# A change to a kernel

A Trainium2 kernel in Tile for eight cores. Each change is traced through the code before it is run; then its result is given, and at the end why.

## The inputs

From the reference program:

~~~python
D_MODEL = 1024
BATCH = 1
SEQ = 512
DEPTH = 2
CHUNK = 64
Q_BLOCK = 128
EPS = 1e-6
ML_HEADS = 4
ML_HD = 256
ML_W = ML_HEADS * ML_HD
ML_CONV = 4
GLA_HEADS = 4
GLA_DK = 64
GLA_DV = 128
GLA_WK = GLA_HEADS * GLA_DK
GLA_W = GLA_HEADS * GLA_DV
GLA_RANK = 16
GLA_TAU = 16.0
DSA_HEADS = 4
DSA_HD = 128
DSA_W = DSA_HEADS * DSA_HD
IDX_HEADS = 8
IDX_DIM = 64
TOPK_MAX = 256
REL_BUCKETS = 32
REL_MAX_DIST = 128
D_MIX = ML_W + GLA_W + DSA_W
COLUMN_LAYOUT = (
    ('ml_q', ML_W), ('ml_k', ML_W), ('ml_v', ML_W), ('ml_o', ML_W), ('ml_z', ML_W),
    ('ml_i', ML_HEADS), ('ml_f', ML_HEADS),
    ('gla_q', GLA_WK), ('gla_k', GLA_WK), ('gla_v', GLA_W), ('gla_a', GLA_RANK), ('gla_r', GLA_W),
    ('dsa_q', DSA_W), ('dsa_k', DSA_W), ('dsa_v', DSA_W), ('dsa_z', DSA_W),
    ('idx_q', IDX_HEADS * IDX_DIM), ('idx_k', IDX_DIM), ('idx_w', IDX_HEADS),
)
N_IN = sum(width for _, width in COLUMN_LAYOUT)
kernel_name = 'hybrid_mlstm_gla_dsa_block'
def setup_float32(seed: int = 0) -> dict:
    key = jax.random.key(0)
    ks = jax.random.split(key, 16)
    f32 = jnp.float32
    def nrm(k, shape, scale):
        return jax.random.normal(k, shape, f32) * scale
    x = nrm(ks[0], (BATCH, SEQ, D_MODEL), 1.0)
    norm_g = 1.0 + nrm(ks[1], (DEPTH, D_MODEL), 0.02)
    w_in = nrm(ks[2], (DEPTH, D_MODEL, N_IN), D_MODEL ** -0.5)
    ml_conv_w = nrm(ks[3], (DEPTH, ML_CONV, 2 * ML_W), ML_CONV ** -0.5)
    ml_conv_b = nrm(ks[4], (DEPTH, 2 * ML_W), 0.02)
    ml_b_i = nrm(ks[5], (DEPTH, ML_HEADS), 0.1)
    ml_b_f = jnp.linspace(3.0, 6.0, ML_HEADS, dtype=f32)[None, :] + nrm(ks[6], (DEPTH, ML_HEADS), 0.1)
    ml_norm_g = 1.0 + nrm(ks[7], (DEPTH, ML_W), 0.02)
    gla_w_a = nrm(ks[8], (DEPTH, GLA_RANK, GLA_WK), GLA_RANK ** -0.5)
    gla_b_a = nrm(ks[9], (DEPTH, GLA_WK), 0.02)
    gla_norm_g = 1.0 + nrm(ks[10], (DEPTH, GLA_W), 0.02)
    dsa_q_g = 1.0 + nrm(ks[11], (DEPTH, DSA_HD), 0.02)
    dsa_k_g = 1.0 + nrm(ks[12], (DEPTH, DSA_HD), 0.02)
    w_out = nrm(ks[13], (DEPTH, D_MIX, D_MODEL), D_MIX ** -0.5)
    rel_bias = nrm(ks[14], (REL_BUCKETS, DSA_HEADS), 0.2)
    return {'x': x, 'norm_g': norm_g, 'w_in': w_in, 'ml_conv_w': ml_conv_w, 'ml_conv_b': ml_conv_b,
            'ml_b_i': ml_b_i, 'ml_b_f': ml_b_f, 'ml_norm_g': ml_norm_g, 'gla_w_a': gla_w_a,
            'gla_b_a': gla_b_a, 'gla_norm_g': gla_norm_g, 'dsa_q_g': dsa_q_g, 'dsa_k_g': dsa_k_g,
            'w_out': w_out, 'rel_bias': rel_bias}
def setup_float32(seed=0):
    import zlib
    import numpy as np
    out = dict(_drawn_inputs(seed))
    spreads = {}
    factors = {'ml_conv_b': 7.647,
     'ml_b_i': 64.0,
     'ml_norm_g': 4.67,
     'gla_b_a': 8.0,
     'gla_norm_g': 7.009,
     'dsa_q_g': 8.0,
     'dsa_k_g': 8.0,
     'rel_bias': 19.316}
    for name, (base, spread) in spreads.items():
        noise = np.random.default_rng([zlib.crc32(name.encode()), seed]).standard_normal(out[name].shape)
        drawn = base * np.exp(spread * noise) if base else spread * noise
        out[name] = jnp.asarray(drawn.astype(out[name].dtype))
    for name, factor in factors.items():
        out[name] = (out[name] * factor).astype(out[name].dtype)
    return out
def setup_inputs():
    return {k: jnp.asarray(v).astype(jnp.bfloat16) for k, v in setup_float32(0).items()}
~~~

## The kernel

This version passes the check below. Parts that the changes do not touch are left out, as marked.

~~~python
import math
import numpy as np
import ml_dtypes
from concourse import mybir, bass
from concourse.libnrt import get_dma_mask_from_physical, logical_to_physical_core_id
ACT = mybir.ActivationFunctionType
ALU = mybir.AluOpType
AX = mybir.AxisListType
bf = mybir.dt.bfloat16
f32 = mybir.dt.float32
EPS = 1e-6
G8 = [list(range(8))]
# ... lines 13 to 24 left out
NR = 8
# ... lines 26 to 54 left out
def kernel(tc, ins, outs):
    nc = tc.nc
    V, S, P, T, SY = nc.vector, nc.scalar, nc.gpsimd, nc.tensor, nc.sync
    pid = nc.partition_id()
    hd = pid % 4
# ... lines 60 to 64 left out
    c_rev = nc.inline_tensor(np.ascontiguousarray(np.eye(128, dtype=b16)[::-1]), name="c_rev")
    c_tri = nc.inline_tensor(np.concatenate([tri, (1.0 - tri) * np.float32(1e30)], 1).astype(np.float32), name="c_tri")
    mid = (r <= 63).astype(np.float32)[:, None]
    c_trd = nc.inline_tensor(np.concatenate([tri - mid, mid, 1.0 - mid, np.ones((128, 1), np.float32)], 1).astype(np.float32), name="c_trd")
# ... lines 69 to 75 left out
    c_io = nc.inline_tensor(np.concatenate([np.tile(np.arange(8.0), (128, 1)), np.where(r < 64, -1 / 16, 1 / 16)[:, None], np.where(r < 64, np.log(0.125), 0.0)[:, None]], 1).astype(np.float32), name="c_io")
    with tc.sbuf_pool(name="sb", bufs=1) as sp, tc.psum_pool(name="ps", bufs=1) as pp, tc.tile_pool(name="dr", bufs=1, space=bass.MemoryType.DRAM) as dp:
# ... lines 78 to 86 left out
        def st(shape, dt=f32, name=None, **kw):
            return pools[-1].tile(list(shape), dt, name=name, **kw)
# ... lines 89 to 91 left out
        def local(fn, nm, *a):
            with tc.sbuf_pool(name=nm, bufs=1, reuse_waits="tile") as q:
                pools.append(q)
                fn(*a)
                pools.pop()
        xs = st([128, 4, 1024], bf, "xs", tag="big")
        xv = ins["x"][0].rearrange("(n p) d -> p n d", p=128)
        idb = st([128, 128], bf, "idb")
        S.dma_start(out=idb[:], in_=c_idb[:, :])
        for n in range(4):
            SY.dma_start(out=xs[:, n, :], in_=xv[:, n, :])
# ... lines 103 to 113 left out
        S.dma_start(out=g0[:], in_=ins["norm_g"][0].rearrange("(k p) -> p k", p=128))
        S.dma_start(out=ohs[:], in_=c_oh[:, bass.ds(384 - hd * 128, 640)])
        S.dma_start(out=rbs[:], in_=ins["rel_bias"][:, :])
# ... lines 117 to 120 left out
        trd = st([128, 131], f32, "trd")
# ... lines 122 to 129 left out
        onecol = st([128, 1], bf, "onecol")
        V.memset(onecol[:], 1.0)
# ... lines 132 to 134 left out
        wo = []
        ysA = st([128, 512], bf, "ysA")
        ysB = [st([128, 256], bf, f"ysB{a}") for a in range(2)]
        kvs = st([128, 1024], bf, "kvs")
        P.memset(kvs[:], 0.0)
        scr = dp.tile([2560], bf, name="scr")
        g0f = st([128, 8], f32, "g0f")
        def warm_pe(k, ps=None):
            if ps is None:
                ps = mm()
            for _ in range(k):
                T.matmul(ps[:], lhsT=wz[:, 0:128], rhs=wz[:], start=True, stop=True)
        def rsq(out, in_, n):
            P.tensor_scalar(out, in_, 1.0 / n, EPS, ALU.mult, ALU.add)
            P.tensor_tensor(out=out, in0=out, in1=mhalf[: out.shape[0], : out.shape[1]], op=ALU.pow)
        rs = st([128, 4], f32, "rs")
        hrs = st([128, 4], f32, "hrs")
        rs2 = st([128, 4], f32, "rs2")
        rsh = st([128, 4], f32, "rsh")
        rbc = st([128, 512], f32, "rbc")
        PE = mybir.EngineType.PE
        POOL = mybir.EngineType.Pool
        def rs_vec():
            V.tensor_scalar(hrs[:], rs[:], 0.5, None, ALU.mult)
            V.tensor_tensor(rs2[:], rs[:], rs[:], ALU.mult)
# ... lines 160 to 166 stand in the diff
            r2 = st([128, 2, 4], bf, "rs_hl")
            rb = st([128, 2, 4, 128], bf, "rb_hl")
            V.tensor_copy(r2[:, 0, :], rs[:])
            V.tensor_tensor(r2[:, 1, :], rs[:], r2[:, 0, :], ALU.subtract)
            V.tensor_copy(rb[:], r2[:].unsqueeze(3).to_broadcast([128, 2, 4, 128]))
            return rb
        def rs_spread(ps, rb):
            for n in range(4):
                for a in range(2):
                    T.matmul(ps[:, n * 128:(n + 1) * 128], lhsT=rb[:, a, n, :], rhs=idb[:], start=a == 0, stop=a == 1)
        bsb = st([4, 640], bf, "bsb")
        rev = st([128, 128], bf, "rev")
# ... lines 179 to 185 stand in the diff
        PRE.__enter__()
        wps = ac()
        warm_pe(5, wps)
        def sq(n):
            S.activation(sqj[:], xs[:, n, :], ACT.Square, accum_out=ss[:, n:n + 1])
        pts = [pp.tile([128, 2, 512], bf, name="xt", tag=tg, bufs=nb) for tg, nb in (("mm", 4),) * 4 + (("tp", 2),) * 2 + (("ac", 2),)]
        where = [(0, 0), (0, 1), (1, 0), (2, 0), (3, 0), (4, 0), (5, 0), (6, 0)]
        xt = [pts[a][:, b, :] for a, b in where]
        for n in range(4):
            for k in range(8):
                T.transpose(xt[k][:, n * 128:(n + 1) * 128], xs[:, n, k * 128:(k + 1) * 128], idb[:])
            if n < 3:
                warm_pe(2, wps)
        sq(0)
        sq(1)
        V.tensor_copy(g0f[:], g0[:])
        V.scalar_tensor_tensor(sqd[:], xs[:, 2, :], 1.0, xs[:, 2, :], ALU.mult, ALU.mult, accum_out=ss[:, 2:3])
# ... lines 203 to 211 stand in the diff
        P.memset(W[0][0:1, 0, 0:512], 0.0)
# ... lines 213 to 224 stand in the diff
        def ml_loads(l):
            def ld(nm):
                o, i = load(l, ML[nm], bass.ds(hd * 256 + OFF["ml_" + nm], 256), 256)
                SY.dma_start(out=o, in_=i)
            c = Ctx()
            for nm, col in (("dk", "dsa_k"), ("dv", "dsa_v")):
                o, i = load(l, ML[nm], bass.ds(hd * 128 + OFF[col], 128), 128)
                SY.dma_start(out=o, in_=i)
            c.cw = perm([128, 4, 4], bf, f"cw{l}")
            c.cb = perm([128, 4], bf, f"cb{l}")
            if l == 0:
                SY.dma_start(out=idf[:], in_=c_idf[:, :])
            for m in ("i", "f"):
                o, i = load(l, ML[m], bass.ds(hd + OFF["ml_" + m], 1), 1)
                SY.dma_start(out=o, in_=i)
            ld("z")
            for a in range(2):
                SY.dma_start(out=c.cb[:, 2 * a:2 * a + 2], in_=ins["ml_conv_b"][l][bass.ds(hd * 256 + a * 1024, 256)].rearrange("(d p) -> p d", p=128))
                for d in range(2):
                    SY.dma_start(out=c.cw[:, a * 2 + d, :], in_=ins["ml_conv_w"][l][:, bass.ds(hd * 256 + a * 1024 + d * 128, 128)].rearrange("j p -> p j"))
            c.bif = perm([128, 2], bf, f"bif{l}")
            SY.dma_start(out=c.bif[:, 0:1], in_=ins["ml_b_i"][l:l + 1, bass.ds(hd, 1)].partition_broadcast(128))
            SY.dma_start(out=c.bif[:, 1:2], in_=ins["ml_b_f"][l:l + 1, bass.ds(hd, 1)].partition_broadcast(128))
            ld("k")
            ld("q")
            for nm in ("v", "o"):
                ld(nm)
            c.g = perm([128, 2], bf, f"mlg{l}")
            SY.dma_start(out=c.g[:], in_=ins["ml_norm_g"][l][bass.ds(hd * 256, 256)].rearrange("(d p) -> p d", p=128))
            return c
        def gd_loads(l, c, part):
            def small(o, i):
                SY.dma_start(out=o, in_=i)
            def head(nm, col, n):
                o, i = load(l, GD[nm], bass.ds(hd * n + OFF[col], n), n)
                SY.dma_start(out=o, in_=i)
            if part == 0:
                c.wa = perm([17, 128], bf, f"wa{l}")
                c.small = perm([128, 4], bf, f"gsm{l}")
                c.ikk = sp.tile([128, 8, 128], bf, name=f"ikk{l}", tag=f"ikk{l}")
                o, i = load(l, GD["iw"], slice(OFF["idx_w"], OFF["idx_w"] + 8), 8)
                wv = ins["w_in"][l].rearrange("(k p) c -> p k c", p=128)[:, :, OFF["idx_k"]:OFF["idx_k"] + 64]
                for a in range(2):
                    SY.dma_start(out=c.ikk[:, :, a * 64:(a + 1) * 64], in_=wv)
                o2, i2 = load(l, GD["ga"], slice(OFF["gla_a"], OFF["gla_a"] + 16), 16)
                SY.dma_start(out=o2, in_=i2)
                SY.dma_start(out=o, in_=i)
                for a in range(2):
                    o, i = load(l, a * 256, slice(OFF["idx_q"] + a * 256, OFF["idx_q"] + a * 256 + 256), 256)
                    SY.dma_start(out=o, in_=i)
            elif part == 1:
                head("gv", "gla_v", 128)
                head("gr", "gla_r", 128)
            elif part == 2:
                head("gq", "gla_q", 64)
                head("gk", "gla_k", 64)
            elif part == 5:
                for a in range(2):
                    small(c.wa[0:16, a * 64:(a + 1) * 64], ins["gla_w_a"][l][:, bass.ds(hd * 64, 64)])
                    small(c.wa[16:17, a * 64:(a + 1) * 64], ins["gla_b_a"][l:l + 1, bass.ds(hd * 64, 64)])
            elif part == 6:
                small(c.small[:, 1:2], ins["gla_norm_g"][l][bass.ds(hd * 128, 128)].unsqueeze(1))
                small(c.small[:, 2:3], ins["dsa_q_g"][l].unsqueeze(1))
                small(c.small[:, 3:4], ins["dsa_k_g"][l].unsqueeze(1))
            else:
                nm = "q" if part == 3 else "z"
                o, i = load(l, GD["d" + nm], slice(OFF["dsa_" + nm], OFF["dsa_" + nm] + 512), 512)
                SY.dma_start(out=o, in_=i)
        def wo_loads(l):
            cs = bass.ds(pid * 128, 128)
            w = ins["w_out"][l]
            for a in range(2):
                SY.dma_start(out=wo[-1][:, 8 * a:8 * a + 8, :], in_=w[1024 * a:1024 * a + 1024, cs].rearrange("(k p) c -> p k c", p=128))
        def proj(c, w, ct):
# ... lines 299 to 304 left out
            c.pres[ct] = pre
        def ml1(l, c):
            w = W[l]
            c.pres = {}
# ... lines 309 to 318 left out
            for n in range(4):
# ... lines 320 to 322 left out
                S.activation(jk[:], ps[:, 0:128], ACT.Square, scale=rs[:, n:n + 1], accum_out=ssk[:, n:n + 1])
                S.activation(kf[:, n, :], ps[:, 0:128], ACT.Copy, scale=rs[:, n:n + 1])
                V.tensor_scalar(kvs[:, 512 + n * 128:640 + n * 128], ps[:, 128:256], rs[:, n:n + 1], None, ALU.mult)
# ... lines 326 to 330 left out
            def pb_(n):
# ... lines 332 to 336 left out
                S.activation(tz[:], pb[:, 0:256], ACT.Tanh, scale=hrs[:, n:n + 1])
                V.scalar_tensor_tensor(c.zz[:, n, :], tz[:], 1.0, pb[:, 0:256], ALU.add, ALU.mult)
            pr = ac()
            rs_spread(pr, rb)
            S.activation(rbc[:], pr[:], ACT.Copy)
# ... lines 342 to 347 left out
            S.activation(kvs[:, 0:512], pt[:], ACT.Copy)
            pb_(3)
        def ml2(l, c, send_a):
# ... lines 351 to 394 left out
            def pa_(n):
                pa = mm()
# ... lines 397 to 426 left out
            def gate2():
# ... lines 428 to 434 left out
                V.tensor_tensor(c.Md[:], Mb[:], mskf.unsqueeze(1).to_broadcast([128, 4, 128]), ALU.add)
# ... lines 436 to 438 left out
                V.tensor_reduce(Mc[:], mx[:], AX.X, ALU.add)
                V.tensor_tensor(Mc[:], Mc[:], Fs[:], ALU.add)
                c.fl = st([128, 4], f32, "fl")
                S.activation(c.fl[:], Mc[:], ACT.Exp, scale=-1.0)
# ... lines 443 to 460 left out
            with tc.manual_schedule(engines={mybir.EngineType.DVE, mybir.EngineType.Activation}):
                ml_tail(c, w, send_a)
        def ml_e(c):
            c.E = []
            for i in range(4):
                n = 512 - 128 * i
                E = st([128, n], f32, f"E{i}", tag=f"E{i}")
                S.activation(E[:, 0:128], c.Md[:, i, :], ACT.Exp, scale=-1.0, bias=c.a[:, i:i + 1])
                if i < 3:
                    S.activation(E[:, 128:], c.Mf[:, 128 * (i + 1):], ACT.Exp, scale=-1.0, bias=c.a[:, i:i + 1])
                c.E.append(E)
            c.Wt = []
        def ml_qk(c, i):
# ... lines 474 to 479 left out
            c.Wt.append(wt)
# ... lines 481 to 488 left out
        def ml_tail(c, w, send_a):
            w4, den, ssr, t2, yb, fl, nd = c.w4, c.den, c.ssr, c.t2, c.yb, c.fl, c.nd
            def pa_mm(pa, n, ks):
                for k in ks:
                    T.matmul(pa[:], lhsT=Xn(k, n), rhs=w[:, k, 512:1024], start=k == 0, stop=k == 7)
            def pa_ev(pa, n):
                S.activation(c.vt[:, n, 0:256], pa[:, 0:256], ACT.Copy, scale=rs[:, n:n + 1])
                S.activation(c.to[:, n, :], pa[:, 256:512], ACT.Tanh, scale=hrs[:, n:n + 1])
# ... lines 497 to 501 left out
            def gated(n, ps):
                V.tensor_copy(den[:, n:n + 1], ps[:, 256:257])
                V.scalar_tensor_tensor(w4[:, n, :], c.to[:, n, :], 1.0, ps[:, 0:256], ALU.add, ALU.mult)
                S.activation(c.junk[:], w4[:, n, :], ACT.Square, accum_out=ssr[:, n:n + 1])
# ... lines 506 to 511 left out
            def t2f(r):
                V.scalar_tensor_tensor(t2[:, r], ssr[:, r], 1.0 / 256.0, den[:, r], ALU.mult, ALU.add)
# ... lines 514 to 550 left out
            V.tensor_scalar(ysA[:, 256:512], pt[1][:], c.gf[:, 1:2], None, ALU.mult)
            ps3 = pv(3)
            S.activation(ysA[:, 0:256], pt[0][:], ACT.Copy, scale=c.gf[:, 0:1])
            send_a()
# ... lines 555 to 557 left out
            den_c(r1)
            t2f(r1)
            ybf(V, 2)
            ybf(V, 3)
            ndf(2)
            ndf(3)
            pt = out_mm(2)
            S.activation(ysB[0][:], pt[0][:], ACT.Copy, scale=c.gf[:, 0:1])
            V.tensor_scalar(ysB[1][:], pt[1][:], c.gf[:, 1:2], None, ALU.mult)
# ... lines 567 to 576 stand in the diff
            P.memset(iqT[:], 0.0)
            c.ro = keep([128, 2], f32, "ro")
            V.tensor_copy(c.ro[:, 0:1], rs[:, bass.ds(hd, 1)])
            V.tensor_copy(c.ro[:, 1:2], hrs[:, bass.ds(hd, 1)])
            c.epr = epr = keep([128, 1], f32, "epr")
            V.tensor_scalar(epr[:], c.ro[:, 0:1], c.ro[:, 0:1], 1.0 / EPS, ALU.mult, ALU.mult)
            V.reciprocal(epr[:], epr[:])
            ps = mm()
            for k in range(8):
                T.matmul(ps[:], lhsT=ikk[:, k, :], rhs=Xr(k), start=k == 0, stop=k == 7)
            c.ikT = ikT = keep([128, 512], bf, "ikT")
            V.tensor_copy(ikT[:], ps[:])
            c.rb = rs_bcast()
            pw = ac((128, 8))
            for k in range(8):
                T.matmul(pw[:], lhsT=c.xo[:, k, :], rhs=w[:, k, GD["iw"]:GD["iw"] + 8], start=k == 0, stop=k == 7)
            c.aiw = aiw = keep([128, 8], f32, "aiw")
            c.sgn = sgn = keep([128, 8], bf, "sgn")
            S.activation(aiw[:], pw[:], ACT.Abs)
            S.activation(sgn[:], pw[:], ACT.Sign)
            c.at = at = keep([128, 4, 16], bf, "at")
            pga = tpf((128, 64))
            for n in range(4):
                for k in range(8):
                    T.matmul(pga[:, n * 16:(n + 1) * 16], lhsT=Xn(k, n), rhs=w[:, k, GD["ga"]:GD["ga"] + 16], start=k == 0, stop=k == 7)
            for n in range(4):
                S.activation(at[:, n, :], pga[:, n * 16:(n + 1) * 16], ACT.Copy, scale=rs[:, n:n + 1])
            if l == 0:
                for a, b in ((0, 512), (512, 640)):
                    ps = (mm, ac)[a // 512]((4, b - a))
                    T.matmul(ps[:], lhsT=rbs[:], rhs=ohs[:, a:b], start=True, stop=True)
                    S.activation(bsb[:, a:b], ps[:], ACT.Copy)
        def bias_stores(part):
            if part == 0:
                SY.dma_start(out=scr[:].rearrange("(h k) -> h k", h=4), in_=bsb[:])
                return
            row = scr[:]
            for h in range(4):
                SY.dma_start(out=biasT[:, h, :], in_=bass.AP(row.tensor, row.offset + h * 640, [[1, 128], [1, 512]]))
        def bis(c, i, jf):
            s, cnt, xx, ux = c.s, c.cnt, c.xx, c.ux
            if i == 0:
                V.tensor_scalar(jf[:], s[:], 2.0 ** (NR - 1), 0.0, ALU.is_ge, ALU.add, accum_out=cnt[:, 0:1])
                V.tensor_scalar(xx[:, 1:2], cnt[:, 0:1], 127.5, 0.5, ALU.is_ge, ALU.add)
            else:
                V.scalar_tensor_tensor(jf[:], s[:], 2.0 ** (i - NR), xx[:, i:i + 1].to_broadcast([128, 512]), ALU.mult, ALU.is_ge, accum_out=cnt[:, i:i + 1])
                V.tensor_scalar(ux[:, i:i + 1], xx[:, i:i + 1], 2.0, 0.5 if i < NR - 1 else 1.0, ALU.mult, ALU.subtract)
                V.scalar_tensor_tensor(xx[:, i + 1:i + 2], cnt[:, i:i + 1], 127.5, ux[:, i:i + 1], ALU.is_ge, ALU.add)
        CUT = 8
        def gd2(l, c):
# ... lines 627 to 630 left out
            for q2 in range(2):
                ps = mm((128, 256))
                for q in range(2):
                    for k in range(8):
                        o = GD["iq"] + (q2 * 2 + q) * 128
                        T.matmul(ps[:, q * 128:(q + 1) * 128], lhsT=w[:, k, o:o + 128], rhs=c.xo[:, k, :], start=k == 0, stop=k == 7)
                pv2 = ps[:].rearrange("p (a b) -> p a b", a=2)
                S.activation(iqT[0:64, 4 * q2:4 * q2 + 4:2, :], pv2[0:64], ACT.Copy)
                S.activation(iqT[64:128, 4 * q2 + 1:4 * q2 + 4:2, :], pv2[64:128], ACT.Copy)
            rhs_ = {}
            def score(h):
# ... lines 642 to 644 left out
                if h % 2 == 0:
                    S.activation(rh[:], ps[:], ACT.Relu, scale=aiw[:, h:h + 1])
# ... lines 647 to 656 left out
            S.activation(aT[0:16, :], pat[0:16, :], ACT.Copy)
# ... lines 658 to 661 left out
            for h in range(8):
# ... lines 663 to 669 left out
                if h == 1:
# ... lines 671 to 673 left out
                    S.activation(e1[:], e1[:], ACT.Exp, scale=-1.0)
                if h == 3:
                    S.activation(la[:], pg[:], ACT.Relu, scale=-1.0)
# ... lines 677 to 681 left out
            P.tensor_tensor(out=sn[:], in0=sm[:], in1=admT[:, 0:512], op=ALU.add)
            V.tensor_scalar(q[:, 1:2], q[:, 0:1], rowc[:, 0:1], None, ALU.mult)
            c.jf = jf = keep([128, 512], bf, "jf")
            V.scalar_tensor_tensor(jf[:], sm[:], q[:, 1:2], zer[:].to_broadcast([128, 512]), ALU.add, ALU.max, accum_out=q[:, 2:3])
# ... lines 686 to 689 left out
            V.scalar_tensor_tensor(q[:, 5:6], q[:, 4:5], rowc[:, 2:3], q[:, 1:2], ALU.mult, ALU.add)
            V.reciprocal(q[:, 7:8], q[:, 6:7])
            V.tensor_scalar(s[:], sn[:], q[:, 5:6], q[:, 7:8], ALU.add, ALU.mult)
            if l == 0:
                gd_loads(0, c, 4)
                bias_stores(1)
            c.uu = uu = keep([128, 512], f32, "uu")
            P.tensor_scalar(uu[:], s[:], -1.0, 2.0 ** NR + 1.0, ALU.mult, ALU.add)
# ... lines 698 to 727 left out
            pq = mm()
# ... lines 729 to 778 left out
            sps = tpf()
# ... lines 780 to 784 left out
            for n in (1, 2):
                P.tensor_tensor(out=sft[:], in0=Sf[:, n - 1, :], in1=pe_[0:64, 1, n:n + 1].to_broadcast([64, 128]), op=ALU.mult)
                P.tensor_tensor(out=Sf[:, n, :], in0=Sf[:, n, :], in1=sft[:], op=ALU.add)
            S.activation(c.tr[:, 2, :], v2[:, 128:256], ACT.Tanh, scale=hrs[:, 2:3])
            S.activation(c.rr[:, 2, :], v2[:, 128:256], ACT.Copy)
            vr_out(3, v3)
            P.tensor_tensor(out=c.tr[:], in0=c.tr[:], in1=c.rr[:], op=ALU.mult)
            P.tensor_tensor(out=c.rr[:], in0=c.rr[:], in1=c.tr[:], op=ALU.add)
            for i in range(1, CUT):
                bis(c, i, jf)
        def gd3(l, c, kvr):
            s, uu, gv, rr, tr, smf, qkB, A, Sf = c.s, c.uu, c.gv, c.rr, c.tr, c.smf, c.qkB, c.A, c.Sf
            L = []
            def logits(h):
                ps = mm()
                L.append(ps)
                T.matmul(ps[:], lhsT=c.qT[:, h, :], rhs=kvr[:, h, 0:512], start=True, stop=False)
                T.matmul(ps[:], lhsT=rev[:], rhs=biasT[:, h, :], start=False, stop=False)
# ... lines 803 to 808 left out
            base = c.xx[:, NR:NR + 1]
            V.tensor_scalar(jf[:], s[:], base, 0.0, ALU.is_ge, ALU.add, accum_out=cc8[:, 0:1])
            V.scalar_tensor_tensor(ju[:], s[:], base, uu[:], ALU.is_ge, ALU.mult)
# ... lines 812 to 814 left out
            S.activation(Sb[:].rearrange("p a b -> p (a b)"), Sf[:].rearrange("p a b -> p (a b)"), ACT.Copy)
# ... lines 816 to 820 left out
            V.scalar_tensor_tensor(j8[:], io8[:, 0:8], cc8[:, 2:3], m8[:], ALU.is_equal, ALU.mult, accum_out=cc8[:, 3:4])
# ... lines 822 to 845 left out
            def zp(ks):
                for k in ks:
                    T.matmul(pz[:], lhsT=c.xo[:, k, :], rhs=W[l][:, k, GD["dz"]:GD["dz"] + 512], start=k == 0, stop=k == 7)
            zp(range(3))
            pts = {}
            def mx(h):
                V.tensor_reduce(nmx[:, h:h + 1], L[h][:], AX.X, ALU.max, negate=True)
# ... lines 853 to 860 left out
            def pv(h):
                if h % 2 == 0:
                    po.append(mm((128, 256)))
                for n in range(4):
                    T.matmul(po[h // 2][:, (h % 2) * 128:(h % 2) * 128 + 128], lhsT=PT[h][:, n * 128:(n + 1) * 128], rhs=kvr[:, h, 512 + n * 128:640 + n * 128], start=n == 0, stop=n == 3)
# ... lines 866 to 873 left out
            for n in range(4):
                S.activation(jg[:], o[:, n * 128:(n + 1) * 128], ACT.Square, scale=rs[:, n:n + 1], accum_out=sso[:, n:n + 1])
# ... lines 876 to 887 left out
            S.activation(tzd[:], pz[:], ACT.Tanh, scale=c.ro[:, 1:2])
# ... lines 889 to 893 left out
            S.activation(ysA[:], ptg[:], ACT.Copy, scale=smf[:, 1:2])
            V.scalar_tensor_tensor(zd[:], tzd[:], 1.0, pz[:], ALU.add, ALU.mult)
            c.fns = (trp, pv, cfs, cpt, ydh, yd)
        def gd4(l, c, kvr, send):
            trp, pv, cfs, cpt, ydh, yd = c.fns
            def half(a):
                ptz = pp.tile([128, 256], bf, name="ptz", tag="mm", bufs=4)
                for h in (0, 1):
                    T.transpose(ptz[:, h * 128:(h + 1) * 128], yd[:, 2 * a + h, :], idb[:])
                S.activation(ysB[a][:], ptz[:], ACT.Copy)
                send(a)
            trp(2)
            pv(1)
            cfs(0, 4)
            cpt(2)
            ydh(0)
            ydh(1)
            trp(3)
            pv(2)
            cpt(3)
            half(0)
            pv(3)
            ydh(2)
            ydh(3)
            half(1)
        admT = st([128, 1024], bf, "admT")
# ... lines 920 to 931 stand in the diff
                SY.dma_start(out=rowc[:], in_=c_row[bass.ds(hd * 128, 128), :])
            else:
                SY.dma_start(out=trm[:], in_=c_tri[:, :])
                SY.dma_start(out=gown[:], in_=ins["norm_g"][1][bass.ds(pid * 128, 128)].unsqueeze(1))
        gate = st([128, 2], bf, "gate")
        def after(dst):
# ... lines 938 to 1029 stand in the diff
                    for n in range(2):
                        T.matmul(ph[q][:, n * 128:(n + 1) * 128], lhsT=xsl[:, 2 * q + n, :], rhs=idb[:], start=False, stop=False)
# ... lines 1032 to 1074 stand in the diff
                    for a in range(2):
                        T.matmul(pq[n][:], lhsT=x1[:, a, sl], rhs=idb[:], start=a == 0, stop=False)
                warm_pe(4, ac())
# ... lines 1078 to 1116 stand in the diff
~~~

## The check

Each version is built for the chip and then run in the instruction-level simulator with its race detector on. The run must end, and the outputs must be finite and agree with the reference within bounds. A version can fail by a data race, a semaphore race, a deadlock, NaN or inf, wrong values, a read of memory that it has not written, or a refusal by the build. The simulator fills memory that was never written with NaN and refuses most reads of bytes that still belong to an earlier tile. Tile gives a tile its slot at its first write; tiles of one tag take their slots in the order in which the code first writes them, while other ready work may be reordered; a deadlock over slots is found when the kernel is built.

## Change 1, to the kernel above

~~~diff
--- before.py
+++ after.py
@@ -160,7 +160,7 @@
             V.tensor_scalar(rsh[:], rs2[:], 0.5, None, ALU.mult)
         def rs_small(l):
             if l == 1:
-                V.tensor_reduce(ss[:], rxx_[1][:, :, :].rearrange("p r (a t) -> p t r a", a=2), AX.XY, ALU.add)
+                V.tensor_reduce(ss[:], rss[:, :, :].rearrange("p r (a t) -> p t r a", a=2), AX.XY, ALU.add)
                 rsq(rs[:], ss[:], 1024.0)
                 rs_vec()
         def rs_bcast():
@@ -179,7 +179,7 @@
         ss = st([128, 4], f32, "ss")
         sqj = st([128, 1024], bf, "sqj", tag="snd")
         sqd = st([128, 1024], bf, "sqd", tag="x1")
-        xg0 = st([128, 8, 512], bf, "xg0", tag="X")
+        rxx = st([128, 2, 8, 256], bf, "rxx")
         region = tc.manual_schedule(engines={POOL, PE, mybir.EngineType.SP})
         region.__enter__()
         PRE = tc.manual_schedule(engines={mybir.EngineType.DVE, mybir.EngineType.Activation})
@@ -203,9 +203,9 @@
         sq(3)
         for k in range(8):
             if k in (2, 4, 6):
-                S.activation(xg0[:, k, :], xt[k], ACT.Copy, scale=g0f[:, k:k + 1])
+                S.activation(rxx[:, :, k, :], xt[k].rearrange("p (a t) -> p a t", a=2), ACT.Copy, scale=g0f[:, k:k + 1])
             else:
-                V.tensor_scalar(xg0[:, k, :], xt[k], g0f[:, k:k + 1], None, ALU.mult)
+                V.tensor_scalar(rxx[:, :, k, :], xt[k].rearrange("p (a t) -> p a t", a=2), g0f[:, k:k + 1], None, ALU.mult)
         warm_pe(6, wps)
         xsl = st([128, 4, 128], bf, "xsl")
         P.tensor_copy(xsl[:], xs[:, :, bass.ds(pid * 128, 128)])
@@ -213,12 +213,11 @@
         rsq(rs[:], ss[:], 1024.0)
         rs_vec()
         PRE.__exit__(None, None, None)
-        rxx_ = []
         hq, hr = hd // 2, hd % 2
         def Xr(k):
-            return rxx_[0][:, :, k, :] if rxx_ else xg0[:, k, :]
+            return rxx[:, :, k, :]
         def Xn(k, n):
-            return rxx_[0][:, n // 2, k, (n % 2) * 128:(n % 2) * 128 + 128] if rxx_ else xg0[:, k, n * 128:(n + 1) * 128]
+            return rxx[:, n // 2, k, (n % 2) * 128:(n % 2) * 128 + 128]
         def load(l, dst, src, n):
             wv = ins["w_in"][l].rearrange("(k p) c -> p k c", p=128)
             return W[l][:, :, dst:dst + n], wv[:, :, src]
@@ -567,10 +566,7 @@
         def gd1(l, c):
             w = W[l]
             c.xo = keep([128, 8, 128], bf, "xo")
-            if l == 0:
-                V.tensor_copy(c.xo[:], xg0[:, :, bass.ds(hd * 128, 128)])
-            else:
-                V.tensor_copy(c.xo[:], rxx_[0][:, bass.ds(hq, 1), :, bass.ds(hr * 128, 128)].rearrange("p a k t -> p (a k) t"))
+            V.tensor_copy(c.xo[:], rxx[:, bass.ds(hq, 1), :, bass.ds(hr * 128, 128)].rearrange("p a k t -> p (a k) t"))
             rs_small(l)
             ikk = c.ikk
             c.iqT = iqT = keep([128, 8, 128], bf, "iqT")
@@ -920,12 +916,6 @@
         rowc = st([128, 4], f32, "rowc")
         io8 = st([128, 10], f32, "io8")
         x1 = st([128, 2, 512], bf, "x1", tag="x1")
-        def gather(dst, src, body=None):
-            with tc.collective(replica_groups=G8, shared_outs=[dst[:]], sems=1) as cc:
-                inc = cc.remote_dma_broadcast_einops(dst[:], src, remote_sem=cc.sems[0], repeat="R p f -> S p R f")
-                if body is not None:
-                    body()
-                cc.wait_inc(cc.sems[0], inc, acquire=[dst[:]])
         def const_loads(a):
             if a == 0:
                 SY.dma_start(out=admT[:], in_=c_adm[bass.ds(hd * 128, 128), :])
@@ -938,92 +928,70 @@
             SY.dma_start(out=gate[0:1, 0:1], in_=dst[0:1, 0, 0:1])
         ctx = [[None, Ctx()], [None, Ctx()]]
         GE = {mybir.EngineType.DVE, mybir.EngineType.Activation}
-        for l in range(2):
-            c = ctx[l][1]
-            wo.append(st([128, 16, 128], bf, f"wo{l}", tag="wo"))
-            kvr = st([128, 8, 1024], bf, "kvr", tag="big")
-            yA = st([128, 8, 512], bf, "yA", tag="yA")
-            yB = [st([128, 8, 256], bf, f"yB{a}", tag=f"yB{a}") for a in range(2)]
-            with tc.collective(replica_groups=G8, shared_outs=[kvr[:], yA[:], yB[0][:], yB[1][:]], sems=4) as cc:
-                def send(i):
-                    dst, src = ((kvr, kvs), (yA, ysA), (yB[0], ysB[0]), (yB[1], ysB[1]))[i]
-                    return cc.remote_dma_broadcast_einops(dst[:], src[:], remote_sem=cc.sems[i], repeat="R p f -> S p R f")
-                def recv(i):
-                    cc.wait_inc(cc.sems[i], incs[i], acquire=[(kvr, yA, yB[0], yB[1])[i][:]])
-                incs = [0] * 4
-                def ml_arm():
-                    m = ctx[l][0]
-                    ml1(l, m)
-                    incs[0] = send(0)
-                    def send_a():
-                        incs[1] = send(1)
-                    ml2(l, m, send_a)
-                    incs[2] = send(2)
-                    incs[3] = send(3)
-                    warm_pe((12, 8)[l])
-                    if l == 0:
-                        SY.dma_start(out=gate[0:1, 0:1], in_=m.pres[2][0:1, 0:1])
-                        ctx[1][0] = ml_loads(1)
-                    else:
-                        after(rxx_[0][:, 1])
-                    wo_loads(l)
-                    recv(0)
-                def gd_arm():
-                    if l == 0:
-                        incs[0] = send(0)
-                    gd1(l, c)
-                    if l == 1:
-                        incs[0] = send(0)
-                    if l == 0:
-                        gd_loads(0, c, 3)
-                        bias_stores(0)
-                        SY.dma_start(out=rev[:], in_=c_rev[:, :])
-                        const_loads(1)
-                        gd_loads(0, c, 6)
-                    gd2(l, c)
-                    recv(0)
-                    if l == 0:
-                        wo_loads(0)
-                        after(kvr)
-                        for part in (0, 5, 6):
-                            gd_loads(1, ctx[1][1], part)
-                    gd3(l, c, kvr)
-                    incs[1] = send(1)
-                    def send_b(a):
-                        incs[2 + a] = send(2 + a)
-                    gd4(l, c, kvr, send_b)
-                    warm_pe((8, 8)[l])
-                with tc.If(pid < 4) as cond:
-                    if l == 0:
-                        ctx[0][0] = ml_loads(0)
-                        const_loads(1)
-                    local(ml_arm, f"ml_{l}")
-                with cond.Else():
-                    if l == 0:
-                        gd_loads(0, c, 0)
-                        gd_loads(0, c, 5)
-                        const_loads(0)
-                        SY.dma_start(out=io8[:], in_=c_io[:, :])
-                        SY.dma_start(out=trd[:], in_=c_trd[:, :])
-                        gd_loads(0, c, 2)
-                        gd_loads(0, c, 1)
-                    else:
-                        after(rxx_[0][:, 1])
-                        for part in (2, 1, 3, 4):
-                            gd_loads(1, c, part)
-                        wo_loads(1)
-                    with tc.manual_schedule(engines=GE):
-                        local(gd_arm, f"gd_{l}")
-                recv(1)
-                recv(2)
-                recv(3)
-            if l == 0:
+        snd = st([128, 512], bf, "snd", tag="snd")
+        sns = st([128, 8], bf, "sns")
+        sqx = st([128, 512], bf, "sqx")
+        ob = st([128, 512], bf, "ob")
+        rss = st([128, 8, 8], bf, "rss")
+        wot = st([128, 16, 128], bf, "wot")
+        wo.append(wot)
+        kvr = st([128, 8, 1024], bf, "kvr", tag="big")
+        yA = st([128, 8, 512], bf, "yA")
+        yB = [st([128, 8, 256], bf, f"yB{a}") for a in range(2)]
+        incs = [0] * 4
+        with tc.collective(replica_groups=G8, shared_outs=[kvr[:], yA[:], yB[0][:], yB[1][:], rxx[:], rss[:]], sems=15) as cc:
+            def send(l, i):
+                dst, src = ((kvr, kvs), (yA, ysA), (yB[0], ysB[0]), (yB[1], ysB[1]))[i]
+                return cc.remote_dma_broadcast_einops(dst[:], src[:], remote_sem=cc.sems[4 * l + i], repeat="R p f -> S p R f")
+            def recv(l, i, block=False):
+                cc.wait_inc(cc.sems[4 * l + i], incs[i], acquire=[(kvr, yA, yB[0], yB[1])[i][:]], block_collective=block)
+            def ml_arm(l):
+                m = ctx[l][0]
+                ml1(l, m)
+                incs[0] = send(l, 0)
+                def send_a():
+                    recv(l, 0, True)
+                    incs[1] = send(l, 1)
+                ml2(l, m, send_a)
+                incs[2] = send(l, 2)
+                incs[3] = send(l, 3)
+                warm_pe((12, 8)[l])
+                SY.dma_start(out=gate[0:1, 0:1], in_=m.pres[2][0:1, 0:1])
+                if l == 0:
+                    ctx[1][0] = ml_loads(1)
+                wo_loads(l)
+            def gd_arm(l):
+                c = ctx[l][1]
+                if l == 0:
+                    incs[0] = send(l, 0)
+                gd1(l, c)
+                if l == 1:
+                    incs[0] = send(l, 0)
+                    after(c.xo)
+                    for part in (2, 1, 3, 4):
+                        gd_loads(1, c, part)
+                    wo_loads(1)
+                if l == 0:
+                    gd_loads(0, c, 3)
+                    bias_stores(0)
+                    SY.dma_start(out=rev[:], in_=c_rev[:, :])
+                    const_loads(1)
+                    gd_loads(0, c, 6)
+                gd2(l, c)
+                recv(l, 0)
+                if l == 0:
+                    wo_loads(0)
+                    after(c.qT)
+                    for part in (0, 5, 6):
+                        gd_loads(1, ctx[1][1], part)
+                gd3(l, c, kvr)
+                incs[1] = send(l, 1)
+                def send_b(a):
+                    incs[2 + a] = send(l, 2 + a)
+                gd4(l, c, kvr, send_b)
+                warm_pe((8, 8)[l])
+            def exchange():
                 V.tensor_copy(gownf[:], gown[:])
-            if l == 0:
-                rxx = st([128, 2, 8, 256], bf, "rxx", tag="X")
-                rss = st([128, 8, 8], bf, "rss")
-                cx = tc.collective(replica_groups=G8, shared_outs=[rxx[:], rss[:]], sems=3)
-                cc = cx.__enter__()
                 ph = [mm((128, 256)) for _ in range(2)]
                 for q in range(2):
                     T.matmul(ph[q][:], lhsT=zerb[:, 0:128], rhs=onesb[:, 0:256], start=True, stop=False)
@@ -1032,43 +1000,37 @@
                 warm_pe(4)
                 for q in range(2):
                     for h in range(4):
-                        T.matmul(ph[q][:], lhsT=wo[0][:, 8 + h, :], rhs=yA[:, 4 + h, q * 256:(q + 1) * 256], start=False, stop=False)
+                        T.matmul(ph[q][:], lhsT=wot[:, 8 + h, :], rhs=yA[:, 4 + h, q * 256:(q + 1) * 256], start=False, stop=False)
                         if q == 0:
                             for d in range(2):
-                                T.matmul(ph[0][:], lhsT=wo[0][:, 2 * h + d, :], rhs=yA[:, h, d * 256:(d + 1) * 256], start=False, stop=False)
+                                T.matmul(ph[0][:], lhsT=wot[:, 2 * h + d, :], rhs=yA[:, h, d * 256:(d + 1) * 256], start=False, stop=False)
                 warm_pe(2)
-                snd = st([128, 512], bf, "snd", tag="snd")
-                sns = st([128, 8], bf, "sns")
-                sq = st([128, 512], bf, "sq", tag="sq")
                 for p in range(2):
                     for q in range(2):
                         if q == 1:
                             for h in range(4):
-                                T.matmul(ph[1][:], lhsT=wo[0][:, 2 * h + p, :], rhs=yB[p][:, h, :], start=False, stop=False)
+                                T.matmul(ph[1][:], lhsT=wot[:, 2 * h + p, :], rhs=yB[p][:, h, :], start=False, stop=False)
                         for h in (0, 1):
-                            T.matmul(ph[q][:], lhsT=wo[0][:, 12 + 2 * p + h, :], rhs=yB[p][:, 4 + 2 * q:6 + 2 * q, h * 128:(h + 1) * 128], start=False, stop=p == 1 and h == 1)
+                            T.matmul(ph[q][:], lhsT=wot[:, 12 + 2 * p + h, :], rhs=yB[p][:, 4 + 2 * q:6 + 2 * q, h * 128:(h + 1) * 128], start=False, stop=p == 1 and h == 1)
                 for q in range(2):
                     V.tensor_scalar(snd[:, q * 256:(q + 1) * 256], ph[q][:], gownf[:], None, ALU.mult)
-                    S.activation(sq[:, q * 256:(q + 1) * 256], ph[q][:], ACT.Square)
-                ix = [cc.remote_dma_broadcast_einops(rxx[:, q], snd[:, q * 256:(q + 1) * 256], remote_sem=cc.sems[q], repeat="R p f -> S p R f") for q in range(2)]
+                    S.activation(sqx[:, q * 256:(q + 1) * 256], ph[q][:], ACT.Square)
+                ix = [cc.remote_dma_broadcast_einops(rxx[:, q], snd[:, q * 256:(q + 1) * 256], remote_sem=cc.sems[8 + q], repeat="R p f -> S p R f") for q in range(2)]
                 sps = ac((128, 4))
                 for n in range(4):
-                    T.matmul(sps[:, n:n + 1], lhsT=sq[:, n * 128:(n + 1) * 128], rhs=onecol[:], start=True, stop=True)
+                    T.matmul(sps[:, n:n + 1], lhsT=sqx[:, n * 128:(n + 1) * 128], rhs=onecol[:], start=True, stop=True)
                 V.tensor_copy(sns[:, 0:4], sps[:])
                 V.tensor_tensor(sns[:, 4:8], sps[:], sns[:, 0:4], ALU.subtract)
-                ix.append(cc.remote_dma_broadcast_einops(rss[:], sns[:], remote_sem=cc.sems[2], repeat="R p f -> S p R f"))
+                ix.append(cc.remote_dma_broadcast_einops(rss[:], sns[:], remote_sem=cc.sems[10], repeat="R p f -> S p R f"))
                 for q in range(2):
                     S.activation(x1[:, 0, q * 256:(q + 1) * 256], ph[q][:], ACT.Copy)
                 for q in range(2):
                     V.tensor_tensor(x1[:, 1, q * 256:(q + 1) * 256], ph[q][:], x1[:, 0, q * 256:(q + 1) * 256], ALU.subtract)
                 warm_pe(13)
                 for q in range(2):
-                    cc.wait_inc(cc.sems[q], ix[q], acquire=[rxx[:, q]])
-                cc.wait_inc(cc.sems[2], ix[2], acquire=[rss[:]])
-                cx.__exit__(None, None, None)
-                rxx_.append(rxx)
-                rxx_.append(rss)
-            else:
+                    cc.wait_inc(cc.sems[8 + q], ix[q], acquire=[rxx[:, q]])
+                cc.wait_inc(cc.sems[10], ix[2], acquire=[rss[:]])
+            def final():
                 pq = [mm((128, 128)) for _ in range(4)]
                 for n in range(4):
                     sl = slice(n * 128, (n + 1) * 128)
@@ -1078,39 +1040,62 @@
                 for n in range(4):
                     sl = slice(n * 128, (n + 1) * 128)
                     for h in range(4):
-                        T.matmul(pq[n][:], lhsT=yA[:, 4 + h, sl], rhs=wo[1][:, 8 + h, :], start=False, stop=False)
+                        T.matmul(pq[n][:], lhsT=yA[:, 4 + h, sl], rhs=wot[:, 8 + h, :], start=False, stop=False)
                         if n < 2:
                             for d in range(2):
-                                T.matmul(pq[n][:], lhsT=yA[:, h, d * 256 + n * 128:d * 256 + n * 128 + 128], rhs=wo[1][:, 2 * h + d, :], start=False, stop=False)
-                ob = st([128, 512], bf, "ob", tag="ob")
-                fo = rxx_[0]
-                with tc.collective(replica_groups=G8, shared_outs=[fo[:]], sems=4) as cc:
-                    for p in range(2):
+                                T.matmul(pq[n][:], lhsT=yA[:, h, d * 256 + n * 128:d * 256 + n * 128 + 128], rhs=wot[:, 2 * h + d, :], start=False, stop=False)
+                for p in range(2):
+                    for n in range(4):
+                        if n >= 2:
+                            for h in range(4):
+                                T.matmul(pq[n][:], lhsT=yB[p][:, h, (n - 2) * 128:(n - 1) * 128], rhs=wot[:, 2 * h + p, :], start=False, stop=False)
+                        for h in (0, 1):
+                            T.matmul(pq[n][:], lhsT=yB[p][:, 4 + n, h * 128:(h + 1) * 128], rhs=wot[:, 12 + 2 * p + h, :], start=False, stop=p == 1 and h == 1)
+                        if p == 1:
+                            V.tensor_copy(ob[:, n * 128:(n + 1) * 128], pq[n][:])
+                for arm in tc.SwitchCoreId([POOL], n=128):
+                    base = arm.logical - arm.logical % 8
+                    phys = [logical_to_physical_core_id(base + k) for k in range(8)]
+                    me = arm.logical % 8
+                    mask = get_dma_mask_from_physical(phys[me], phys[0])
+                    for n in range(4):
+                        cc.remote_dma(
+                            rxx[:, n // 2, (n % 2) * 4 + me // 2, (me % 2) * 128:(me % 2) * 128 + 128], ob[:, n * 128:(n + 1) * 128],
+                            remote_sem=cc.sems[11 + n], pid=phys[0] % 8, routing_id=arm.pa.rid, dma_engine_mask=mask,
+                        )
+                    if me == 0:
+                        total = sum(get_dma_mask_from_physical(p, phys[0]).bit_count() for p in phys)
                         for n in range(4):
-                            if n >= 2:
-                                for h in range(4):
-                                    T.matmul(pq[n][:], lhsT=yB[p][:, h, (n - 2) * 128:(n - 1) * 128], rhs=wo[1][:, 2 * h + p, :], start=False, stop=False)
-                            for h in (0, 1):
-                                T.matmul(pq[n][:], lhsT=yB[p][:, 4 + n, h * 128:(h + 1) * 128], rhs=wo[1][:, 12 + 2 * p + h, :], start=False, stop=p == 1 and h == 1)
-                            if p == 1:
-                                V.tensor_copy(ob[:, n * 128:(n + 1) * 128], pq[n][:])
-                    for arm in tc.SwitchCoreId([POOL], n=128):
-                        base = arm.logical - arm.logical % 8
-                        phys = [logical_to_physical_core_id(base + k) for k in range(8)]
-                        me = arm.logical % 8
-                        mask = get_dma_mask_from_physical(phys[me], phys[0])
-                        for n in range(4):
-                            cc.remote_dma(
-                                fo[:, n // 2, (n % 2) * 4 + me // 2, (me % 2) * 128:(me % 2) * 128 + 128], ob[:, n * 128:(n + 1) * 128],
-                                remote_sem=cc.sems[n], pid=phys[0] % 8, routing_id=arm.pa.rid, dma_engine_mask=mask,
-                            )
-                        if me == 0:
-                            total = sum(get_dma_mask_from_physical(p, phys[0]).bit_count() for p in phys)
-                            for n in range(4):
-                                cc.wait_inc(cc.sems[n], total, acquire=[fo[:, n // 2, (n % 2) * 4:(n % 2) * 4 + 4]])
+                            cc.wait_inc(cc.sems[11 + n], total, acquire=[rxx[:, n // 2, (n % 2) * 4:(n % 2) * 4 + 4]])
                 for n in range(4):
                     (SY if n % 2 == 0 else S).dma_start(
                         out=outs[0][0, n * 128:(n + 1) * 128, :],
-                        in_=fo[:, n // 2, (n % 2) * 4:(n % 2) * 4 + 4, :].rearrange("p r c -> p (r c)"),
+                        in_=rxx[:, n // 2, (n % 2) * 4:(n % 2) * 4 + 4, :].rearrange("p r c -> p (r c)"),
                     )
+            def run(ml):
+                c = ctx[0][1]
+                if ml:
+                    ctx[0][0] = ml_loads(0)
+                    const_loads(1)
+                else:
+                    gd_loads(0, c, 0)
+                    gd_loads(0, c, 5)
+                    const_loads(0)
+                    SY.dma_start(out=io8[:], in_=c_io[:, :])
+                    SY.dma_start(out=trd[:], in_=c_trd[:, :])
+                    gd_loads(0, c, 2)
+                    gd_loads(0, c, 1)
+                for l in range(2):
+                    if ml:
+                        local(ml_arm, f"ml_{l}", l)
+                    else:
+                        with tc.manual_schedule(engines=GE):
+                            local(gd_arm, f"gd_{l}", l)
+                    for i in (1, 2, 3):
+                        recv(l, i)
+                    (exchange, final)[l]()
+            with tc.If(pid < 4) as cond:
+                run(True)
+            with cond.Else():
+                run(False)
         region.__exit__(None, None, None)
~~~

### Trace

1. Hunks, in order.
 - `rs_small`: the source becomes `rss` by name.
 - `xg0` (tag "X", 8 KiB) gives way to an untagged `rxx` [128,2,8,256].
 - The gain loop writes `rxx[:, :, k, :]`. `Xr`, `Xn` and `xo` read `rxx` in both layers.
 - `gather` is removed.
 - The per-layer collectives, the exchange collective and the final one become one collective with `sems=15` and six shared outputs.
 - `wot`, `kvr`, `yA`, `yB` become single tiles.
 - `ml_arm`'s receive of `kvr` moves into `send_a` with `block_collective`.
 - `after` gates change.
 - `exchange` and `final` become functions called inside one `If`/`Else`.

2. Layout. k=0 writes `rxx[:, :, 0, :]` as [128,2,256] from `xt[0].rearrange("p (a t) -> p a t", a=2)`. k=3 and k=7 do the same through DVE, and k=2, 4, 6 through ScalarE. Token 300 goes to a=1, t=44. `Xn(k, 2)` reads `rxx[:, 1, k, 0:128]`, tokens 256 to 383, which is right. `Xn(7, 3)` reads a=1, 128:256, tokens 384 to 511. For hd=3, `xo` takes hq=1, hr=1, the same tokens. SBUF outputs and PSUM inputs suit both engines. Every byte of `rxx` is written before layer 0 reads it.

3. Names. `rss` and `rxx` are bound in the kernel before any call at l=1 reads them. `sq` was both a function and a tile; the tile is now `sqx`. `local(fn, nm, *a)` passes `l`. `ctx[1][0]` is set by `ml_loads(1)` in `ml_arm(0)`, before `ml_arm(1)` uses it. `incs` is refilled by each branch's own sends before that branch's `recv`.

4. Space and slots. `rxx` keeps 8 KiB. `wot` replaces the "wo" slot, `sqx` and `ob` replace tags "sq" and "ob" at equal size, and `snd` still shares with `sqj`. Growth is nil. `kvr` follows `xs` in "big"; the reads of `xs` (`sq`, the DVE square into `sqd`, transposes, `xsl`) all stand before the collective. `snd` and `x1` take slots from `sqj` and `sqd`, whose last accesses precede the `If`. No later holder is waited for.

5. Can a fast core overwrite a slow core's `rxx` while layer 0 still reads it? The entry signal no longer protects, because reads follow it. Core X sends `snd` only after `ph` was accumulated from `yB[1]`, whose wait `recv(0, 3)` needs core Y's send 3. On an ml core Y, send 3 needs `ysB[1]`, evacuated from `out_mm` transposes that follow the printed projection reads on the PE queue. The Trainium skill, on TensorE, says that MATMULs start and complete in program order, so those reads are over. On a gd core Y, `xo` (a DVE copy) and `ikT` feed the scores and `pz` that end in `yd`, `at` feeds the gates that end in `ysA`, which send 1 carries and `ph` reads in `yA`, and `half(1)` transposes `yd` before send 3. So the matmuls into `ph` close this chain.

6. Can layer-1 `kvr` data land on layer-0 reads? On a gd core `kvs` is zeros with no data dependence, so `incs[0] = send(l, 0)` at l=1 looks free to run early. It stands on the POOL queue behind that core's exchange sends, and `manual_schedule` keeps POOL in written order. Those sends wait for `snd`, hence for every peer's send 3. Peer Y's last `kvr` read is `pv(3)`, before `half(1)`. The Trainium skill's DMA page says that a DMA's semaphore wait happens on the issuing sequencer before dispatch, so the later send cannot overtake. Layer 0's `kvr` waits are also done by then: `recv(l, 0)` on gd before `gd3`, and `recv(l, 0, True)` on ml before send 1.

7. `yA` and `yB` in layer 1. An ml core's send 1 follows projections of `Xr(k)`, which need both `rxx[:, 0]` and `rxx[:, 1]` from all eight cores. Core Y sends q=1 only after `ph[1]` stopped, and its last `yB` and `yA` reads are in or before that PE group. A gd core's send 1 rests on the same `rxx` arrival. No early overwrite appears.

8. Source reuse. `kvs` is rewritten by `ml1` in layer 1 while a layer-0 broadcast might still read it. Layer 1 starts after exchange data from all peers, and each peer waited for the layer-0 `kvr` count, ml peers through the new wait in `send_a`. `ysA` and `ysB` are covered by `recv(l, 1)` to `recv(l, 3)`. `snd`, `sns` and `ob` are each sent once.

9. Semaphores. Layer 0 uses 0 to 3, layer 1 uses 4 to 7, exchange 8 to 10, final 11 to 14, which is 15 in all. Each has one use and one wait on every receiving core; the sends raise 11 to 14, and a `wait_inc` awaits them, only where `me == 0`. Different increments cannot meet one wait.

10. Deadlock at `recv(l, 0, True)`? At l=0 gd cores send at once, and ml cores send after `ml1`. At l=1 gd cores send after `gd1`, which needs only exchange data, and ml send 0 precedes the wait in `send_a`. Nobody needs an ml core's send 1 before its own send 0. The order is acyclic.

11. SP queue. In `gd_arm(1)`, `after(c.xo)` waits for a DVE copy of `rxx`, so for the exchange data, and for none of the loads behind it. Parts 2, 1, 3, 4 come after `gd1`, whose printed reads are `ikk`, `iw` and `ga`, loaded by part 0 during layer 0. `gd2` and `gd3` need the new parts and stand after them. `wo_loads(1)` overwrites `wot` after `exchange` read it, a tracked dependence on one tile. `after(c.qT)` reads a tile that `gd3` uses; its writing line is left out. `ml_arm`'s gate now also reads `pres[2]` at l=1, which `proj` sets.

12. `final` writes core 0's `rxx`. Senders have passed `recv(1, 3)`, hence core 0's layer-1 reads ended, by step 5's argument. Output DMAs on core 0 follow the four acquires. Other cores read their own initialised `rxx`. `SwitchCoreId` now sits inside the `If`, and local reads of a shared output precede its acquire; the Trainium skill does not say how the builder treats either, and the printed lines show no refusal.

13. Weighing. No printed line gives a fault. The riskiest access is the remote write into `rxx` during `exchange`, since its entry handshake is gone. It is closed by `recv(l, i)` for i=3 feeding `ph` before `snd`. A builder refusal or a detector report on that reuse remains the main risk. The forecast is a pass.

Verdict before the run: it passes the check (chance of passing: 69 in 100).

### Result

The version passed the check.

## Why change 1 passed

A near version failed with a data race:

~~~text
concourse.bass_interp.WorkerRaceCondition: Worker process crashed during simulation: 1 (exit code 1), 2 (exit code 1), 3 (exit code 1), 4 (exit code 1), 5 (exit code 1), 6 (exit code 1)
Worker 1 raised bass_rust.RaceCondition: Multi-core race on kvr_260: prior op issued by core 6, current op issued by core 6 (detected on core 0)
WRITE(kvr_260) without proper synchronization with prior op WRITE(kvr_260) that updates collective_0_88 to 8, but this WRITE only waited on collective_0_88 >= 0.
[cut]
~~~

From that version to this one:

~~~diff
--- before.py
+++ after.py
@@ -944,6 +944,6 @@
                 dst, src = ((kvr, kvs), (yA, ysA), (yB[0], ysB[0]), (yB[1], ysB[1]))[i]
                 return cc.remote_dma_broadcast_einops(dst[:], src[:], remote_sem=cc.sems[4 * l + i], repeat="R p f -> S p R f")
-            def recv(l, i):
-                cc.wait_inc(cc.sems[4 * l + i], incs[i], acquire=[(kvr, yA, yB[0], yB[1])[i][:]])
+            def recv(l, i, block=False):
+                cc.wait_inc(cc.sems[4 * l + i], incs[i], acquire=[(kvr, yA, yB[0], yB[1])[i][:]], block_collective=block)
             def ml_arm(l):
                 m = ctx[l][0]
@@ -951,4 +951,5 @@
                 incs[0] = send(l, 0)
                 def send_a():
+                    recv(l, 0, True)
                     incs[1] = send(l, 1)
                 ml2(l, m, send_a)
@@ -956,11 +957,8 @@
                 incs[3] = send(l, 3)
                 warm_pe((12, 8)[l])
+                SY.dma_start(out=gate[0:1, 0:1], in_=m.pres[2][0:1, 0:1])
                 if l == 0:
-                    SY.dma_start(out=gate[0:1, 0:1], in_=m.pres[2][0:1, 0:1])
                     ctx[1][0] = ml_loads(1)
-                else:
-                    after(rxx[:, 1])
                 wo_loads(l)
-                recv(l, 0)
             def gd_arm(l):
                 c = ctx[l][1]
@@ -970,4 +968,8 @@
                 if l == 1:
                     incs[0] = send(l, 0)
+                    after(c.xo)
+                    for part in (2, 1, 3, 4):
+                        gd_loads(1, c, part)
+                    wo_loads(1)
                 if l == 0:
                     gd_loads(0, c, 3)
@@ -980,5 +982,5 @@
                 if l == 0:
                     wo_loads(0)
-                    after(kvr)
+                    after(c.qT)
                     for part in (0, 5, 6):
                         gd_loads(1, ctx[1][1], part)
@@ -1085,9 +1087,4 @@
                     gd_loads(0, c, 1)
                 for l in range(2):
-                    if l == 1 and not ml:
-                        after(rxx[:, 1])
-                        for part in (2, 1, 3, 4):
-                            gd_loads(1, ctx[1][1], part)
-                        wo_loads(1)
                     if ml:
                         local(ml_arm, f"ml_{l}", l)
~~~

The weakest place is `kvr` on an ml core. Every core pushes `kvs` into it in layer 0 and again in layer 1, yet no printed ml line reads `kvr`. By default `cc.wait_inc` executes nothing; later accesses to the acquired buffers wait. In the near version, `recv(l, 0)` at the end of `ml_arm` therefore held none of core 0's layer-0 and exchange sends, and core 0 could send all of layer 0 and reach the exchange before its layer-0 `kvr` count.

The message fits. Both writes come from core 6 (a gd core), detected on core 0 (ml, since `pid < 4`). The later write "only waited on collective_0_88 >= 0". Core 6 pushes into `kvr` only by `send(0, 0)` and `send(1, 0)`, so these are the pair.

Here `recv(l, 0, True)` passes `block_collective=block`, a Pool wait that holds the collective's later sends. Core 0's sends 1 to 3 now follow the full layer-0 count. Core 6's exchange sends need `ph`, hence core 0's send 3, and its `send(1, 0)` stands behind them on Pool. Gd cores are held by their own reads of `kvr` in `gd3` and `gd4`. The other changed lines move loads and their gates on the SP queue; none of them makes core 0 wait for `kvr`.

In the earlier kernel each layer opened its own `tc.collective`, which likely supplied the order. The deciding rule is that a default `wait_inc` executes nothing, while a blocking one runs on Pool; the unordered pair comes from the message.

On a chip. No chip run of this version is shown, and a pass in the simulator leaves that open.

The trace in hindsight. The forecast was right. Step 6 decided it: "`recv(l, 0, True)` on ml before send 1", joined to its point that exchange sends need every peer's send 3; step 8 reuses it for `kvs`. Step 13 ranks the `rxx` push as riskiest, while the near version broke on `kvr`.

One false step, step 10: `gd1` "needs only exchange data". It also reads `ikk` and the `iw` and `ga` columns loaded by part 0, as step 11 says; no cycle follows. Steps 5, 6, 9 and 12 also treat a default `recv` as a wait that a core passes. It executes nothing: the later reads of `kvr`, `yA` and `yB` do the waiting, and since those reads exist where these steps need them, their conclusions stand.

The recounts hold: 4+4+3+4 = 15 semaphores, six outputs, 8 KiB for `rxx`, token 300 at a=1, t=44.

The pass settles step 12's doubt about `SwitchCoreId` inside the `If` and early `rxx` reads, for the build and simulator only. Step 5 leans on the left-out body of `out_mm`, step 11 on the unseen writer of `c.qT`.

To carry over. When per-layer collectives are merged into one, check on each core that never reads a pushed buffer that a wait for the first push's count, such as a blocking one, precedes the sends that let peers push into it again; a default `wait_inc` executes nothing, and later accesses to the acquired buffer wait.
